# Moving half of the later adaLN modulation products from VectorE accumulation to TensorE, with matching changes to row buffers and column reduction

A Trainium2 kernel in Tile, reviewed for correctness before it was run.

## The reference

~~~python
import jax
import jax.numpy as jnp
from jax import lax
import numpy as np
D_MODEL = 1024
BATCH = 1
SEQ = 256
DEPTH = 1
D_MIX = D_MODEL
D_ATT = D_MIX // 2
ATT_HEAD_DIM = 64
ATT_HEADS = D_ATT // ATT_HEAD_DIM
D_MLSTM = D_MIX - D_ATT
MLSTM_HEADS = 4
MLSTM_HEAD_DIM = D_MLSTM // MLSTM_HEADS
IN_WIDTH = 3 * D_ATT + 4 * D_MLSTM + 2 * MLSTM_HEADS
MOBA_BLOCK = 256
MOBA_TOPK = 3
MOBA_Q_CHUNK = 32
ROPE_THETA = 10000.0
MLSTM_CHUNK = 128
CONV_WIDTH = 4
N_GROUPS = 4
EXPERTS_PER_GROUP = 8
N_EXPERTS = N_GROUPS * EXPERTS_PER_GROUP
TOP_K_EXPERTS = 2
D_EXPERT = 512
MOE_BLOCK_ROWS = 256
NORM_EPS = 1e-6
NEG_INF = -1e30
kernel_name = "hymba_moba_mlstm_hmoe_layer"
def rms_norm(x, g):
    xf = x.astype(jnp.float32)
    y = xf * lax.rsqrt(jnp.mean(xf * xf, axis=-1, keepdims=True) + NORM_EPS)
    return (y * g.astype(jnp.float32)).astype(x.dtype)
def head_rms_norm(h, g, n_heads):
    b, s, w = h.shape
    hf = h.astype(jnp.float32).reshape(b, s, n_heads, w // n_heads)
    hf = hf * lax.rsqrt(jnp.mean(hf * hf, axis=-1, keepdims=True) + NORM_EPS)
    return (hf.reshape(b, s, w) * g.astype(jnp.float32)).astype(h.dtype)
def modulate(x, g, shift, scale):
    return rms_norm(x, g) * (1.0 + scale[:, None, :]) + shift[:, None, :]
def split_heads(t, n_heads):
    b, s, w = t.shape
    return t.reshape(b, s, n_heads, w // n_heads).transpose(0, 2, 1, 3)
def merge_heads(t):
    b, h, s, d = t.shape
    return t.transpose(0, 2, 1, 3).reshape(b, s, h * d)
def rope(t, positions):
    half = t.shape[-1] // 2
    inv_freq = ROPE_THETA ** (-jnp.arange(half, dtype=jnp.float32) / half)
    ang = positions.astype(jnp.float32)[:, None, :, None] * inv_freq
    cos, sin = jnp.cos(ang), jnp.sin(ang)
    tf = t.astype(jnp.float32)
    t1, t2 = tf[..., :half], tf[..., half:]
    return jnp.concatenate([t1 * cos - t2 * sin, t2 * cos + t1 * sin], axis=-1).astype(t.dtype)
def moba_attention(q, k, v):
    b, h, s, dh = q.shape
    nb = -(-s // MOBA_BLOCK)
    s_pad = nb * MOBA_BLOCK
    pad = ((0, 0), (0, 0), (0, s_pad - s), (0, 0))
    kb = jnp.pad(k, pad).reshape(b, h, nb, MOBA_BLOCK, dh)
    vb = jnp.pad(v, pad).reshape(b, h, nb, MOBA_BLOCK, dh)
    scale = dh ** -0.5
    k_mean = jnp.mean(kb.astype(jnp.float32), axis=3)
    gate = jnp.einsum('bhsd,bhnd->bhsn', q.astype(jnp.float32), k_mean)
    q_blk = jnp.arange(s) // MOBA_BLOCK
    past = jnp.arange(nb)[None, :] < q_blk[:, None]
    gate = jnp.where(past, gate, NEG_INF)
    topk = min(MOBA_TOPK, nb)
    _, sel = lax.top_k(gate, topk)
    sel_valid = sel < q_blk[:, None]
    nqc = s // MOBA_Q_CHUNK
    def to_chunks(t):
        t = t.reshape((b, h, nqc, MOBA_Q_CHUNK) + t.shape[3:])
        return jnp.moveaxis(t, 2, 0)
    bi = jnp.arange(b)[:, None, None]
    hi = jnp.arange(h)[None, :, None]
    def chunk(args):
        q_c, sel_c, valid_c, ci = args
        start = ci * MOBA_Q_CHUNK
        j = start // MOBA_BLOCK
        k_own = lax.dynamic_index_in_dim(kb, j, axis=2, keepdims=False)
        v_own = lax.dynamic_index_in_dim(vb, j, axis=2, keepdims=False)
        q_pos = start + jnp.arange(MOBA_Q_CHUNK)
        k_pos = j * MOBA_BLOCK + jnp.arange(MOBA_BLOCK)
        causal = k_pos[None, :] <= q_pos[:, None]
        qf = q_c.astype(jnp.float32) * scale
        s_own = jnp.where(causal, jnp.einsum('bhqd,bhkd->bhqk', qf, k_own.astype(jnp.float32)), NEG_INF)
        scores = [s_own]
        for r in range(topk):
            k_r = kb[bi, hi, sel_c[..., r]]
            s_r = jnp.einsum('bhqd,bhqkd->bhqk', qf, k_r.astype(jnp.float32))
            scores.append(jnp.where(valid_c[..., r, None], s_r, NEG_INF))
        s_all = jnp.stack(scores, axis=3)
        p = jax.nn.softmax(s_all.reshape(b, h, MOBA_Q_CHUNK, -1), axis=-1).reshape(s_all.shape)
        out = jnp.einsum('bhqk,bhkd->bhqd', p[..., 0, :], v_own.astype(jnp.float32))
        for r in range(topk):
            v_r = vb[bi, hi, sel_c[..., r]]
            out = out + jnp.einsum('bhqk,bhqkd->bhqd', p[..., r + 1, :], v_r.astype(jnp.float32))
        return out.astype(v.dtype)
    out = lax.map(chunk, (to_chunks(q), to_chunks(sel), to_chunks(sel_valid),
                          jnp.arange(nqc, dtype=jnp.int32)))
    return jnp.moveaxis(out, 0, 2).reshape(b, h, s, dh)
def mlstm_chunkwise(q, k, v, i_pre, f_pre):
    b, nh, s, dh = q.shape
    L = MLSTM_CHUNK
    nc = s // L
    q = q.reshape(b, nh, nc, L, dh)
    k = k.reshape(b, nh, nc, L, dh)
    v = v.reshape(b, nh, nc, L, dh)
    logf = jax.nn.log_sigmoid(f_pre).reshape(b, nh, nc, L)
    ig = i_pre.reshape(b, nh, nc, L)
    cum = jnp.cumsum(logf, axis=-1)
    a = cum[..., -1]
    g = a[..., None] - cum + ig
    m_loc = jnp.max(g, axis=-1)
    w = jnp.exp(g - m_loc[..., None])
    c_loc = jnp.einsum('bhcs,bhcse,bhcsd->bhced', w, v, k)
    n_loc = jnp.einsum('bhcs,bhcsd->bhcd', w, k)
    def step(carry, inp):
        c_st, n_st, m_st = carry
        a_c, m_loc_c, c_loc_c, n_loc_c = inp
        m_new = jnp.maximum(a_c + m_st, m_loc_c)
        s_prev = jnp.exp(a_c + m_st - m_new)
        s_loc = jnp.exp(m_loc_c - m_new)
        c_new = s_prev[..., None, None] * c_st + s_loc[..., None, None] * c_loc_c
        n_new = s_prev[..., None] * n_st + s_loc[..., None] * n_loc_c
        return (c_new, n_new, m_new), (c_st, n_st, m_st)
    init = (jnp.zeros((b, nh, dh, dh), jnp.float32),
            jnp.zeros((b, nh, dh), jnp.float32),
            jnp.zeros((b, nh), jnp.float32))
    xs = (jnp.moveaxis(a, 2, 0), jnp.moveaxis(m_loc, 2, 0),
          jnp.moveaxis(c_loc, 2, 0), jnp.moveaxis(n_loc, 2, 0))
    _, (c_prev, n_prev, m_prev) = lax.scan(step, init, xs)
    c_prev = jnp.moveaxis(c_prev, 0, 2)
    n_prev = jnp.moveaxis(n_prev, 0, 2)
    m_prev = jnp.moveaxis(m_prev, 0, 2)
    causal = jnp.tril(jnp.ones((L, L), dtype=bool))
    dmat = jnp.where(causal, cum[..., :, None] - cum[..., None, :] + ig[..., None, :], NEG_INF)
    inter = cum + m_prev[..., None]
    m_t = jnp.maximum(inter, jnp.max(dmat, axis=-1))
    s_qk = jnp.einsum('bhctd,bhcsd->bhcts', q, k) * jnp.exp(dmat - m_t[..., None])
    w_inter = jnp.exp(inter - m_t)
    num = (jnp.einsum('bhcts,bhcse->bhcte', s_qk, v)
           + w_inter[..., None] * jnp.einsum('bhced,bhctd->bhcte', c_prev, q))
    den = jnp.sum(s_qk, axis=-1) + w_inter * jnp.einsum('bhcd,bhctd->bhct', n_prev, q)
    h = num / jnp.maximum(jnp.abs(den), jnp.exp(-m_t))[..., None]
    return h.reshape(b, nh, s, dh)
def causal_conv(u, w, bias):
    ch = u.shape[-1]
    out = lax.conv_general_dilated(u, w[:, None, :], window_strides=(1,),
                                   padding=[(CONV_WIDTH - 1, 0)],
                                   dimension_numbers=('NWC', 'WIO', 'NWC'),
                                   feature_group_count=ch)
    return out + bias
def hier_moe(h, w_rg, b_rg, w_re, b_re, w1, w3, w2):
    t, d = h.shape
    gp = jax.nn.softmax((h @ w_rg + b_rg).astype(jnp.float32), axis=-1)
    g_w, g_idx = lax.top_k(gp, 1)
    el = (h @ w_re + b_re).astype(jnp.float32).reshape(t, N_GROUPS, EXPERTS_PER_GROUP)
    el_sel = jnp.take_along_axis(el, g_idx[:, :, None], axis=1)[:, 0]
    ep = jax.nn.softmax(el_sel, axis=-1)
    e_w, e_loc = lax.top_k(ep, TOP_K_EXPERTS)
    weights = g_w * e_w / jnp.sum(e_w, axis=-1, keepdims=True)
    expert_id = g_idx * EXPERTS_PER_GROUP + e_loc
    n_assign = t * TOP_K_EXPERTS
    flat_e = expert_id.reshape(-1)
    flat_w = weights.reshape(-1)
    flat_tok = jnp.repeat(jnp.arange(t, dtype=jnp.int32), TOP_K_EXPERTS)
    order = jnp.argsort(flat_e)
    sorted_e = flat_e[order]
    counts = jnp.bincount(flat_e, length=N_EXPERTS)
    padded = ((counts + MOE_BLOCK_ROWS - 1) // MOE_BLOCK_ROWS) * MOE_BLOCK_ROWS
    pad_end = jnp.cumsum(padded)
    pad_start = pad_end - padded
    cnt_start = jnp.cumsum(counts) - counts
    dest = pad_start[sorted_e] + (jnp.arange(n_assign) - cnt_start[sorted_e])
    n_rows = n_assign + N_EXPERTS * MOE_BLOCK_ROWS
    n_blocks = n_rows // MOE_BLOCK_ROWS
    row_tok = jnp.zeros((n_rows,), jnp.int32).at[dest].set(flat_tok[order])
    row_w = jnp.zeros((n_rows,), jnp.float32).at[dest].set(flat_w[order])
    block_e = jnp.minimum(jnp.searchsorted(pad_end, jnp.arange(n_blocks) * MOE_BLOCK_ROWS, side='right'),
                          N_EXPERTS - 1)
    xs = h[row_tok].reshape(n_blocks, MOE_BLOCK_ROWS, d)
    def expert_block(args):
        xb, e = args
        return (jax.nn.silu(xb @ w1[e]) * (xb @ w3[e])) @ w2[e]
    ys = lax.map(expert_block, (xs, block_e)).reshape(n_rows, d)
    ys = ys * row_w[:, None].astype(h.dtype)
    return jnp.zeros((t, d), h.dtype).at[row_tok].add(ys)
def setup_inputs(seed: int = 0) -> dict:
    key = jax.random.key(seed)
    ks = jax.random.split(key, 24)
    def nrm(k, shape, scale):
        return jax.random.normal(k, shape, jnp.float32) * scale
    x = nrm(ks[0], (BATCH, SEQ, D_MODEL), 1.0)
    c = nrm(ks[1], (BATCH, D_MODEL), 1.0)
    positions = (jnp.arange(SEQ, dtype=jnp.int32)[None, :]
                 + jax.random.randint(ks[2], (BATCH, 1), 0, 1024, dtype=jnp.int32))
    w_ada = nrm(ks[3], (DEPTH, D_MODEL, 6 * D_MODEL), 0.5 * D_MODEL ** -0.5)
    b_ada = nrm(ks[4], (DEPTH, 6 * D_MODEL), 0.02)
    norm1_g = 1.0 + nrm(ks[5], (DEPTH, D_MODEL), 0.02)
    w_in = nrm(ks[6], (DEPTH, D_MODEL, IN_WIDTH), D_MODEL ** -0.5)
    b_gate = jnp.concatenate([
        nrm(ks[7], (DEPTH, MLSTM_HEADS), 0.1),
        jnp.linspace(3.0, 6.0, MLSTM_HEADS, dtype=jnp.float32)[None, :]
        + nrm(ks[8], (DEPTH, MLSTM_HEADS), 0.1)], axis=-1)
    conv_w = nrm(ks[9], (DEPTH, CONV_WIDTH, 2 * D_MLSTM), CONV_WIDTH ** -0.5)
    conv_b = nrm(ks[10], (DEPTH, 2 * D_MLSTM), 0.02)
    attn_out_g = 1.0 + nrm(ks[11], (DEPTH, D_ATT), 0.02)
    mlstm_out_g = 1.0 + nrm(ks[12], (DEPTH, D_MLSTM), 0.02)
    w_out = nrm(ks[13], (DEPTH, D_MIX, D_MODEL), D_MIX ** -0.5)
    norm2_g = 1.0 + nrm(ks[14], (DEPTH, D_MODEL), 0.02)
    w_rg = nrm(ks[15], (DEPTH, D_MODEL, N_GROUPS), D_MODEL ** -0.5)
    b_rg = nrm(ks[16], (DEPTH, N_GROUPS), 0.01)
    w_re = nrm(ks[17], (DEPTH, D_MODEL, N_EXPERTS), D_MODEL ** -0.5)
    b_re = nrm(ks[18], (DEPTH, N_EXPERTS), 0.01)
    w1 = nrm(ks[19], (DEPTH, N_EXPERTS, D_MODEL, D_EXPERT), D_MODEL ** -0.5)
    w3 = nrm(ks[20], (DEPTH, N_EXPERTS, D_MODEL, D_EXPERT), D_MODEL ** -0.5)
    w2 = nrm(ks[21], (DEPTH, N_EXPERTS, D_EXPERT, D_MODEL), D_EXPERT ** -0.5)
    norm_f_g = 1.0 + nrm(ks[22], (D_MODEL,), 0.02)
    return {"x": x, "c": c, "positions": positions, "w_ada": w_ada, "b_ada": b_ada,
            "norm1_g": norm1_g, "w_in": w_in, "b_gate": b_gate, "conv_w": conv_w,
            "conv_b": conv_b, "attn_out_g": attn_out_g, "mlstm_out_g": mlstm_out_g,
            "w_out": w_out, "norm2_g": norm2_g, "w_rg": w_rg, "b_rg": b_rg,
            "w_re": w_re, "b_re": b_re, "w1": w1, "w3": w3, "w2": w2, "norm_f_g": norm_f_g}
def reference(x, c, positions, w_ada, b_ada, norm1_g, w_in, b_gate, conv_w, conv_b,
              attn_out_g, mlstm_out_g, w_out, norm2_g, w_rg, b_rg, w_re, b_re,
              w1, w3, w2, norm_f_g):
    b, s, d = x.shape
    offs = [D_ATT, 2 * D_ATT, 3 * D_ATT, 3 * D_ATT + 2 * D_MLSTM,
            3 * D_ATT + 3 * D_MLSTM, 3 * D_ATT + 4 * D_MLSTM]
    for l in range(DEPTH):
        mod = jax.nn.silu(c) @ w_ada[l] + b_ada[l]
        sh1, sc1, g1, sh2, sc2, g2 = jnp.split(mod, 6, axis=-1)
        h = modulate(x, norm1_g[l], sh1, sc1)
        proj = h @ w_in[l]
        q_a, k_a, v_a, qk_m, v_m, o_m, gates = jnp.split(proj, offs, axis=-1)
        qa = rope(split_heads(q_a, ATT_HEADS), positions)
        ka = rope(split_heads(k_a, ATT_HEADS), positions)
        attn = merge_heads(moba_attention(qa, ka, split_heads(v_a, ATT_HEADS)))
        attn = head_rms_norm(attn, attn_out_g[l], ATT_HEADS)
        qk_m = jax.nn.silu(causal_conv(qk_m, conv_w[l], conv_b[l]))
        q_m, k_m = jnp.split(qk_m, 2, axis=-1)
        gates = gates.astype(jnp.float32) + b_gate[l].astype(jnp.float32)
        i_pre = jnp.transpose(gates[..., :MLSTM_HEADS], (0, 2, 1))
        f_pre = jnp.transpose(gates[..., MLSTM_HEADS:], (0, 2, 1))
        hm = mlstm_chunkwise(split_heads(q_m, MLSTM_HEADS).astype(jnp.float32),
                             split_heads(k_m, MLSTM_HEADS).astype(jnp.float32) * MLSTM_HEAD_DIM ** -0.5,
                             split_heads(v_m, MLSTM_HEADS).astype(jnp.float32),
                             i_pre, f_pre)
        hm = head_rms_norm(merge_heads(hm), mlstm_out_g[l], MLSTM_HEADS)
        hm = (hm * jax.nn.sigmoid(o_m.astype(jnp.float32))).astype(x.dtype)
        y = jnp.concatenate([attn.astype(x.dtype), hm], axis=-1) @ w_out[l]
        x = x + g1[:, None, :] * y
        h2 = modulate(x, norm2_g[l], sh2, sc2)
        moe = hier_moe(h2.reshape(b * s, d), w_rg[l], b_rg[l], w_re[l], b_re[l],
                       w1[l], w3[l], w2[l]).reshape(b, s, d)
        x = x + g2[:, None, :] * moe
    return rms_norm(x, norm_f_g)
_drawn_inputs = setup_inputs
def setup_inputs(seed=0):
    import zlib
    import numpy as np
    out = dict(_drawn_inputs(seed))
    spreads = {}
    factors = {'norm1_g': 8.0,
     'conv_b': 26.945,
     'attn_out_g': 8.0,
     'mlstm_out_g': 8.0,
     'norm2_g': 5.484,
     'b_rg': 8.0,
     'b_re': 8.0,
     'norm_f_g': 8.139}
    for name, (base, spread) in spreads.items():
        noise = np.random.default_rng([zlib.crc32(name.encode()), seed]).standard_normal(out[name].shape)
        drawn = base * np.exp(spread * noise) if base else spread * noise
        out[name] = jnp.asarray(drawn.astype(out[name].dtype))
    for name, factor in factors.items():
        out[name] = (out[name] * factor).astype(out[name].dtype)
    return out
~~~

## The kernel before

This version passed the check below.

Parts that the change does not touch are left out, as marked.

~~~python
import math
from contextlib import ExitStack
import concourse.bass as bass
import concourse.tile as tile
from concourse import mybir
from concourse.bass import ds
from concourse._compat import with_exitstack
F32 = mybir.dt.float32
F32R = mybir.dt.float32r
I32 = mybir.dt.int32
U32 = mybir.dt.uint32
AF = mybir.ActivationFunctionType
OP = mybir.AluOpType
AX = mybir.AxisListType
D = 1024
S = 256
NE = 32
NQ = NE // 4
CAP = 32
EPS = 1e-6
NEG = -1e30
OVQ = 6
CDEL = 2
LAST = [(0, 256), (256, 128), (384, 128)]
CLAST = 7
MLS = (0, 1, 2, 3)
CT = (3, 5)
PIN = 24
WARM = 28
MACS = (2, 2, 1, 0)
SLOTS = 23
KEEP = 9
@with_exitstack
def tile_hybrid_layer(
    ctx: ExitStack,
    tc: tile.TileContext,
    x: bass.AP,
    pos: bass.AP,
    colp: bass.AP,
    wada: bass.AP,
    win: bass.AP,
    wout: bass.AP,
    wexp: bass.AP,
    out: bass.AP,
):
    nc = tc.nc
    V, A, G, T = nc.vector, nc.scalar, nc.gpsimd, nc.tensor
    parp = ctx.enter_context(tc.tile_pool(name="par", bufs=1))
    ringp = ctx.enter_context(tc.tile_pool(name="ring", bufs=1))
    cst = ctx.enter_context(tc.tile_pool(name="cst", bufs=1))
    wk = ctx.enter_context(tc.tile_pool(name="wk", bufs=1))
    ps = ctx.enter_context(tc.tile_pool(name="ps", bufs=1, space=bass.MemoryType.PSUM))
    def pacc(name):
        return ps.tile([128, 512], F32, name=name, tag="acc", bufs=4)
    def psm(name):
        return ps.tile([128, 512], F32, name=name, tag="sm", bufs=2)
    def pA(name):
        return ps.tile([128, 512], F32, name=name, tag="A", bufs=1)
    def pY(name):
        return ps.tile([128, 512], F32, name=name, tag="Y", bufs=1)
    def u2(name, shape=(128, 512), dt=F32):
        return wk.tile(list(shape), dt, name=name, tag="u2", bufs=6)
    def small(name, shape, dt=F32):
        return cst.tile(list(shape), dt, name=name)
    colt = parp.tile([128, 96], F32, name="colt")
    nc.sync.dma_start(colt, colp[:, 0:96])
    xt = small("xt", [128, 2, D])
    post = small("post", [128, 2], I32)
    nc.scalar.dma_start(post, pos)
    c_col = colt[:, 0:8]
    n1g = colt[:, 8:16]
    n2g = colt[:, 16:24]
    gain = colt[:, 24:32]
    convb = colt[:, 32:40]
    bada = colt[:, 40:88]
    nfc = colt[:, 88:96]
    srcs = {"a": wada, "i": win, "o": wout, "e": wexp}
    subs = [("i", j, 2 * m + k) for m in range(4) for j in (1, 0, 2) for k in range(2)]
    subs += [("i", j, k) for j in (3, 4, 6, 5) for k in range(8)]
    subs += [("o", j, 4 * h + k) for h in range(2) for j in range(2) for k in range(4)]
    def both(kind, j):
        return [(kind, j, 0), (kind, j, 1)]
    order = []
    for m in range(4):
        order += [("a", 2 + m // 2, m % 2)] + [("i", j, (m - 1) // 2, (m - 1) % 2) for j in (0, 2) if m > 1]
        order += [("a", m // 2, m % 2)] + [("i", j, m // 2, m % 2) for j in ((1, 0, 2), (1,), (1,), (1, 0, 2))[m]]
    ah = [("a", j, h) for j in range(4, 10) for h in range(2)]
    ih = [("i", j, h) for j in (3, 4, 6, 5) for h in range(2)] + [("o", 0, 0), ("o", 1, 0)]
    for a_, i_ in zip(ah, ih):
        order += [a_, i_]
    order += ah[len(ih):] + [("o", 0, 1), ("o", 1, 1)] + both("a", 10) + both("a", 11)
    for e in range(0, NE, 4):
        order += [("e", 3 * (e + i) + j, h) for j in range(2) for h in range(2) for i in range(4)]
        order += [("e", 3 * (e + i) + 2, h) for h in range(2) for i in range(4)]
    chunks = {}
    nissued = [0]
    floating = set()
    def behind(i):
        ins = i.ins
        prev = next((x for x in reversed(nc.cur_bb.bb.instructions)
                     if x is not ins and x.engine == ins.engine and x.name not in floating), None)
        if prev is None:
            return
        tc.add_manual_dep(ins, prev.name, mybir.DependencyInfo(mybir.DependencyClass.NoSync,
                                                               mybir.DependencyReason.DATA), reason="order")
# ... lines 106 to 111 left out
    def issue():
# ... lines 113 to 120 left out
        t = ringp.tile([128, 2048], F32, name=f"w{kind}{j}_{h}", tag="w", bufs=SLOTS)
# ... lines 122 to 143 left out
    def fill():
        while nissued[0] < len(order) and (live[0] + keep[0] < SLOTS or order[nissued[0]][3:] == (1,)):
            issue()
    def big(name, shape, dt=F32):
# ... lines 148 to 150 left out
        return ringp.tile(list(shape), dt, name=name, tag="w", bufs=SLOTS)
# ... lines 152 to 157 left out
    nrow = [0]
    def arow(n=512):
        i = nrow[0] % 3
        nrow[0] += 1
        return rowb[:, i * 512:i * 512 + n]
    fill()
    def wt(kind, j, k):
        n = 1024 if kind == "e" else 512
        per = 2048 // n
        return chunks[kind, j, k // per][:, (k % per) * n:(k % per + 1) * n]
# ... lines 168 to 184 left out
    def take(kind, j, k):
        assert subs[nused[0]] == (kind, j, k)
        nused[0] += 1
        split_to(nused[0])
        return parts.pop((kind, j, k))
    def ahead():
        split_to(nused[0] + 3)
# ... lines 192 to 195 left out
    G.affine_select(ident, ident, [[-1, 128]], OP.not_equal, 1.0, base=0, channel_multiplier=1)
    ones = small("ones", [128, 128])
    V.memset(ones, 1.0)
    gsel = small("gsel", [128, 8])
    V.tensor_reduce(gsel, ident.rearrange("p (g i) -> p i g", g=4)[:, 0:8], AX.X, OP.add)
    misc = big("misc", [128, 2048])
    cmask = misc[:, 512:640]
# ... lines 203 to 208 left out
    us = small("us", [128, 128])
    G.affine_select(us, ones, [[1, 128]], OP.is_gt, 0.0, base=0, channel_multiplier=-1)
    G.memset(cmask, 0.0)
    G.affine_select(cmask, cmask, [[-1, 128]], OP.is_ge, NEG, base=0, channel_multiplier=1)
    G.memset(nsel, 0.0)
    G.affine_select(nsel, nsel, [[-1, 4], [0, 128]], OP.not_equal, 1.0, base=0, channel_multiplier=1)
    iot = small("iot", [128, CAP])
    G.iota(iot, [[1, CAP]], base=1, channel_multiplier=0, allow_small_or_imprecise_dtypes=True)
    ion32 = iot[:, 0:NE]
    ionf = small("ionf", [128, 8])
    G.iota(ionf, [[1, 8]], base=0, channel_multiplier=0, allow_small_or_imprecise_dtypes=True)
    vaug = wk.tile([128, 2, 4, 130], F32, name="vaug", tag="s4", bufs=2)
    V.memset(vaug[:, :, :, 128:130], 1.0)
    posf = small("posf", [128, 2])
    invf = rowt[:, 44:76]
    rt = u2("rt")
    ang, kq, sh_, ch_ = [rt[:, i * 64:(i + 1) * 64].rearrange("p (t f) -> p t f", t=2) for i in range(4)]
    c1 = 6.28125
# ... lines 227 to 252 left out
        y = small(name + "_y", [128, n])
        q = small(name + "_q", [128, n])
        V.tensor_scalar(y.bitcast(I32), v.bitcast(I32), -0.5, 1597463007.0, op0=OP.mult, op1=OP.add)
        for _ in range(3):
            V.tensor_tensor(q, y, y, OP.mult)
            V.scalar_tensor_tensor(q, q, -0.5, v, op0=OP.mult, op1=OP.mult)
            V.scalar_tensor_tensor(y, q, 1.5, y, op0=OP.add, op1=OP.mult)
        return y
    def transpose2(src, kk, p):
        for j in range(2):
            for t in range(2):
                T.transpose(p[:, j * 256 + t * 128:j * 256 + t * 128 + 128],
                            src[:, t, (2 * kk + j) * 128:(2 * kk + j + 1) * 128], ident)
    xT = big("xT", [128, 8, S])
    hh = big("hh", [128, 8, S], F32R)
    hl = big("hl", [128, 8, S], F32R)
    pinned[0] = True
    wp = pA("warm")
    def fillers(n):
        for _ in range(n):
            P(T.transpose(wp[:, 0:128], ident, ident))
    fillers(WARM)
    xps = [pacc(f"tp{kk}") for kk in range(4)]
    for kk in range(4):
        transpose2(xt, kk, xps[kk])
    def x_evac(eng, kk):
        dst, src = xT[:, 2 * kk:2 * kk + 2], xps[kk].rearrange("p (j n) -> p j n", j=2)
        P(V.tensor_copy(dst, src) if eng is V else A.activation(dst, src, AF.Copy))
    ss1 = small("ss1", [128, 2])
    epsb = small("epsb", [128, 1])
    V.memset(epsb, EPS)
    P(A.activation(ss1[:, 0:1], epsb, AF.Sqrt))
    for t in range(2):
        P(A.activation(hl[:, 4 * t:4 * t + 4].rearrange("p k n -> p (k n)"), xt[:, t], AF.Square,
                       accum_out=ss1[:, t:t + 1]))
    v1 = small("v1", [128, 2])
    r1 = small("r1", [128, 2])
    q1 = small("q1", [128, 2])
    rd = u2("rd", [128, 2, 128])
    R1 = u2("R1", [128, 256])
    behind(A.activation(q1, ss1, AF.Sqrt, scale=1.0 / D, bias=epsb))
    def norm1_scale():
        P(V.tensor_scalar(v1, ss1, 1.0 / D, EPS, op0=OP.mult, op1=OP.add))
        P(V.reciprocal(r1, q1))
        P(V.tensor_tensor(q1, r1, r1, OP.mult))
        P(V.scalar_tensor_tensor(q1, q1, -0.5, v1, op0=OP.mult, op1=OP.mult))
        P(V.scalar_tensor_tensor(r1, q1, 1.5, r1, op0=OP.add, op1=OP.mult))
    def norm1_rows():
        p = psm("rp")
        for t in range(2):
            P(A.activation(rd[:, t], ident, AF.Copy, scale=r1[:, t:t + 1]))
            P(T.matmul(p[:, t * 128:(t + 1) * 128], ones, rd[:, t], start=True, stop=True))
        P(A.activation(R1, p[:, 0:256], AF.Copy))
    modc = small("modc", [128, 48])
    macs = []
    rada = {}
    def mac1(j, k):
        if k == 0:
            rada[j] = arow()
        r, w = rada[j], wt("a", j, k)
        if k == 0:
            i = V.tensor_scalar(r, w, cs[:, 0:1], None, op0=OP.mult)
        else:
            i = V.scalar_tensor_tensor(r, w, cs[:, k:k + 1], r, op0=OP.mult, op1=OP.add)
        behind(i)
        if k % 4 == 3:
            done()
        if k == 7:
            pend.append((j, nstep[0]))
    pend = []
    nstep = [0]
    def cols(wait=0, last=9):
        while pend and pend[0][1] + wait <= nstep[0] and pend[0][0] <= last:
            j = pend.pop(0)[0]
            ada_cols(j, rada[j])
    todo = [(j, k) for j in range(4, 10) for k in range(8)]
    def mac(n):
        nstep[0] += 1
        cols(CDEL, CLAST)
        for _ in range(n):
            if todo:
                mac1(*todo.pop(0))
    def ada_cols(j, r, pf=psm):
        p = pf("modp")
        for b in range(4):
            T.matmul(p[:, b:b + 1], r[:, b * 128:(b + 1) * 128], ones[:, 0:1], start=True, stop=True)
        i = V.tensor_tensor(modc[:, 4 * j:4 * j + 4], p[:, 0:4], bada[:, 4 * j:4 * j + 4], OP.add)
        floating.add(i.ins.name)
    def ada_half(j, h):
        p = psm("adap")
        w = chunks["a", j, h].rearrange("p (k n) -> p k n", k=8)
        for kk in range(2):
            for g in range(4):
                k = 4 * kk + g
                P(T.matmul(p[32 * g:32 * g + 32, 0:256], cs[:, k:k + 1].to_broadcast([128, 32]), w[:, k],
                           start=kk == 0, stop=kk == 1))
        done()
        r = arow(256)
        P(V.tensor_copy(r, p[:, 0:256]))
        return j, h, p, r
    def ada_half_cols(half):
        j, h, p, r = half
        for b in range(2):
            P(T.matmul(p[:, 256 + b:257 + b], r[:, b * 128:(b + 1) * 128], gsel[:, 0:1], start=True, stop=True))
        c0 = 4 * j + 2 * h
        P(V.tensor_tensor(modc[:, c0:c0 + 2], p[:, 256:258], bada[:, c0:c0 + 2], OP.add))
    def ada_pe(j, pf):
        p = pf("adap")
        for kk in range(2):
            for g in range(4):
                behind(T.matmul(p[32 * g:32 * g + 32, :], cs[:, 4 * kk + g:4 * kk + g + 1].to_broadcast([128, 32]),
                                wt("a", j, 4 * kk + g), start=kk == 0, stop=kk == 1))
            done()
        r = u2(f"ada{j}")
        A.activation(r, p, AF.Copy)
        return r
    def ada_bcast(j, r, dst, pf=psm, pin=lambda i: i):
        p = pf("gbp")
        pin(T.matmul(p, gsel[:, 0:1].to_broadcast([128, 128]), r, start=True, stop=False))
        for b in range(4):
            pin(T.matmul(p[:, b * 128:(b + 1) * 128], bada[:, 4 * j + b:4 * j + b + 1].to_broadcast([128, 128]), ident,
                         start=False, stop=b == 3))
        A.activation(dst, p, AF.Copy)
    def row_bcast(c, dst, pf=psm):
        p = pf("gbp")
        for b in range(4):
            T.matmul(p[:, b * 128:(b + 1) * 128], c[:, b:b + 1].to_broadcast([128, 128]), ident,
                     start=True, stop=True)
        A.activation(dst, p, AF.Copy)
    a1 = small("a1", [128, 8])
    def mod_a1(m):
        sl = slice(2 * m, 2 * m + 2)
        P(V.scalar_tensor_tensor(a1[:, sl], modc[:, 8 + 2 * m:10 + 2 * m], 1.0, n1g[:, sl],
                                 op0=OP.add, op1=OP.mult))
    def mod_scale(m):
        for k in range(2 * m, 2 * m + 2):
            P(V.scalar_tensor_tensor(xT[:, k], xT[:, k], a1[:, k:k + 1], R1, op0=OP.mult, op1=OP.mult))
    def mod_shift(m):
        for k in range(2 * m, 2 * m + 2):
            P(A.activation(hh[:, k], xT[:, k], AF.Identity, bias=modc[:, k:k + 1]))
            P(A.activation(xT[:, k], xT[:, k], AF.Identity, bias=modc[:, k:k + 1]))
    def mod_lo(k):
        P(V.tensor_tensor(hl[:, k], xT[:, k], hh[:, k].bitcast(F32), OP.subtract))
    G.memset(wg32, 0.0)
    x_evac(V, 0)
    norm1_scale()
    x_evac(V, 1)
    half = ada_half(2, 0)
    fillers(4)
    norm1_rows()
    ada_half_cols(half)
    mod_a1(0)
    half = ada_half(0, 0)
    fillers(4)
    mod_scale(0)
    split_to(2)
    ada_half_cols(half)
    fillers(8)
    mod_shift(0)
    x_evac(A, 2)
    x_evac(A, 3)
    def ip(p, j, k):
        wh, wl = take("i", j, k)
        ahead()
        ts = [(t, slice(t * 128, (t + 1) * 128)) for t in range(2)]
        for t, tt in ts:
            P(T.matmul(p[t], hh[:, k, tt], wh, start=k == 0, stop=False))
            P(T.matmul(p[t], hh[:, k, tt], wl, start=False, stop=False))
        for t, tt in ts:
            P(T.matmul(p[t], hl[:, k, tt], wh, start=False, stop=k == 7))
    def cvk(p, j, k):
        wh, wl = take("i", j, k)
        ahead()
        for c in range(4):
            o = p[c // 2][:, (c % 2) * 256:(c % 2 + 1) * 256]
            cc = slice(c * 128, (c + 1) * 128)
            T.matmul(o, wh[:, cc], hh[:, k], start=k == 0 and c % 2 == 0, stop=False)
            T.matmul(o, wh[:, cc], hl[:, k], start=False, stop=False)
            T.matmul(o, wl[:, cc], hh[:, k], start=False, stop=k == 7 and c % 2 == 1)
    pk = [pacc("pk0"), pacc("pk1")]
    pq = [pacc("pq0"), pacc("pq1")]
    pv = [pA("pv0"), pY("pv1")]
    for m in range(3):
        j, h = (m + 1) // 2, (m + 1) % 2
        mod_lo(2 * m)
        mod_lo(2 * m + 1)
        if m == 0:
            rope_angles()
            rope_tables()
# ... lines 442 to 457 left out
    gt = small("gt", [128, 2, 8])
    gp = psm("gp")
    for kk in range(2):
        for g in range(4):
            T.matmul(gp[32 * g:32 * g + 32, 0:256], wg32[:, 4 * kk + g], xT[:, 4 * kk + g],
                     start=kk == 0, stop=kk == 1)
    gr = u2("gr", [128, 256])
    V.tensor_copy(gr, gp[:, 0:256])
    ropd = big("ropd", [128, 2, D])
# ... lines 467 to 470 left out
    v_sb = wk.tile([128, 2, 512], F32, name="v_sb", tag="s4", bufs=2)
    def rope(p, dst, t):
        src = p.rearrange("p (h c f) -> p h c f", h=8, c=2)
        dv = dst[:, t].rearrange("p (h c f) -> p h c f", h=8, c=2)
        b = u2("ropeb")
        bv = b.rearrange("p (h c f) -> p h c f", h=8, c=2)
        for c in range(2):
# ... lines 478 to 482 left out
    def qk_transpose(src, dst):
        for t in range(2):
            p = psm("qkt")
            for b in range(4):
                T.transpose(p[:, b * 128:(b + 1) * 128], src[:, t, b * 128:(b + 1) * 128], ident)
            A.activation(dst[:, :, t * 128:(t + 1) * 128], p.rearrange("p (b n) -> p b n", b=4), AF.Copy)
    for k in range(6, 8):
        ip(pk, 1, k)
        mac(2)
    gp2 = psm("gp2")
    for t in range(2):
        T.matmul(gp2[:, t * 8:t * 8 + 8], gr[:, t * 128:(t + 1) * 128], gsel, start=True, stop=True)
    V.tensor_tensor(gt, gp2[:, 0:16].rearrange("p (t n) -> p t n", t=2),
                    rowt[:, None, 0:8].to_broadcast([128, 2, 8]), OP.add)
# ... lines 497 to 507 left out
    for k in range(6, 8):
        ip(pq, 0, k)
        mac(2)
    qk_transpose(k_r, kT)
    for t in range(2):
# ... lines 513 to 522 left out
    def gate_rows():
        pf = pA("pf")
        T.matmul(pf[:, 0:4], uu[:, 0:128], nlf[:, 0], start=True, stop=True)
        T.matmul(pf[:, 4:8], ones, nlf[:, 0], start=True, stop=False)
        T.matmul(pf[:, 4:8], uu[:, 0:128], nlf[:, 1], start=False, stop=True)
        V.tensor_copy(nF, pf[:, 0:8].rearrange("p (t n) -> p t n", t=2))
        V.scalar_tensor_tensor(nrc, gt[:, :, 0:4], -1.0, nF, op0=OP.mult, op1=OP.subtract)
        pr = pY("pr")
        T.matmul(pr[0:4, 0:256], nlf[:, 0], uu, start=True, stop=False)
        T.matmul(pr[0:4, 128:256], nlf[:, 1], uu[:, 0:128], start=False, stop=False)
        T.matmul(pr[0:4, 0:128], gt[:, 0, 0:4], ident, start=False, stop=False)
        T.matmul(pr[0:4, 128:256], gt[:, 1, 0:4], ident, start=False, stop=True)
        V.tensor_scalar(mrow, pr[0:4, 0:256], 0.0, None, op0=OP.max)
        V.tensor_tensor_scan(mr, mrow, mrow, 0.0, op0=OP.max, op1=OP.max)
# ... lines 537 to 542 left out
    def attn_s(h):
        p = psm("s_ps")
        b, o = h // 2, 64 * (h % 2)
        for t in range(2):
            T.matmul(p[:, t * 128:t * 128 + 128 * (t + 1)], qT[o:o + 64, b, t * 128:(t + 1) * 128],
                     kT[o:o + 64, b, 0:128 * (t + 1)], start=True, stop=True)
        dg = p.rearrange("p (b n) -> p b n", b=4)[:, 0:3:2, :]
        V.tensor_tensor(dg, dg, cmask[:, None, :].to_broadcast([128, 2, 128]), OP.add)
        V.tensor_reduce(mx[:, h, 0:1], p[:, 0:128], AX.X, OP.max)
        V.tensor_reduce(mx[:, h, 1:2], p[:, 128:384], AX.X, OP.max)
        V.tensor_scalar(mx[:, h], mx[:, h], -0.125, None, op0=OP.mult)
        e = u2("ex", [128, 384])
        for t in range(2):
            A.activation(e[:, t * 128:t * 128 + 128 * (t + 1)], p[:, t * 128:t * 128 + 128 * (t + 1)], AF.Exp,
                         scale=0.125, bias=mx[:, h, t:t + 1], accum_out=rs[:, h, t:t + 1])
        att[h] = e
    def attn_t(h):
        e = att[h]
        p = pA("pt_ps")
        for b in range(3):
            T.transpose(p[:, b * 128:(b + 1) * 128], e[:, b * 128:(b + 1) * 128], ident)
        pt = u2("ptT", [128, 384])
        A.activation(pt, p[:, 0:384], AF.Copy)
        att[h] = pt
    def attn_pv(h):
        if h % 4 == 0:
            pvt[0] = pY("pv_ps")
        pt = att.pop(h)
        o = (h % 4) * 64
        p = pvt[0]
        vs = slice(h * 64, h * 64 + 64)
        T.matmul(p[:, o:o + 64], pt[:, 0:128], v_sb[:, 0, vs], start=True, stop=True)
        T.matmul(p[:, 256 + o:256 + o + 64], pt[:, 128:256], v_sb[:, 0, vs], start=True, stop=False)
        T.matmul(p[:, 256 + o:256 + o + 64], pt[:, 256:384], v_sb[:, 1, vs], start=False, stop=True)
    def attn_raw(g):
        p = pvt[0].rearrange("p (t n) -> p t n", t=2)
        A.activation(cat[:, :, g * 256:(g + 1) * 256], p, AF.Copy)
    def attn_fin():
# ... lines 581 to 583 left out
        for t in range(2):
            sq = u2("sq")
            A.activation(sq, cat[:, t, 0:512], AF.Square)
            V.tensor_reduce(ms[:, t], sq.rearrange("p (h f) -> p h f", h=8), AX.X, OP.add)
# ... lines 588 to 602 left out
            u = p[c // 2][:, (c % 2) * 256:(c % 2 + 1) * 256]
            for s_ in range(1, 4):
                V.scalar_tensor_tensor(cv[:, ch, s_:], u[:, 0:S - s_], convw[:, 3 - s_, ch:ch + 1],
                                       cv[:, ch, s_:], op0=OP.mult, op1=OP.add)
    em = small("em", [128, 2, 4])
    def em_cols():
        pmc = pY("pmc")
        for t in range(2):
            T.transpose(pmc[:, t * 4:t * 4 + 4], mr[:, t * 128:(t + 1) * 128], ident[0:4, 0:4])
        behind(V.tensor_tensor(em, nF, pmc[:, 0:8].rearrange("p (t n) -> p t n", t=2), OP.subtract))
        A.activation(em, em, AF.Exp)
    SP = {}
    def ml_e(h):
        pm = pA("mb_ps")
        T.matmul(pm[:, 0:256], nsel[:, h], mr, start=True, stop=True)
        e = u2("ee", [128, 384])
        A.activation(e[:, 0:256], pm[:, 0:256], AF.Relu, bias=nrc[:, 0, h:h + 1])
        A.activation(e[:, 256:384], pm[:, 128:256], AF.Relu, bias=nrc[:, 1, h:h + 1])
        A.activation(e, e, AF.Exp, scale=-1.0)
        for b in (0, 2):
            G.affine_select(e[:, b * 128:b * 128 + 128], e[:, b * 128:b * 128 + 128], [[1, 128]], OP.is_ge, 0.0,
                            base=0, channel_multiplier=-1)
        SP[h] = e
    def ml_s(h):
        p = psm("ms_ps")
        T.matmul(p[:, 0:256], cv[:, 4 + h, 0:128], cv[:, h, :], start=True, stop=True)
        T.matmul(p[:, 256:384], cv[:, 4 + h, 128:256], cv[:, h, 128:256], start=True, stop=True)
        V.scalar_tensor_tensor(SP[h], p[:, 0:384], 128.0 ** -0.5, SP[h], op0=OP.mult, op1=OP.mult)
    g1b = wk.tile([128, D], F32, name="g1b", tag="g1b")
    side = [lambda: attn_s(0), lambda: attn_s(1)]
    def t_then_s(h):
        attn_t(h)
        if h + 2 < 8:
            attn_s(h + 2)
    def pv_then_fin(h):
        attn_pv(h)
        if h % 4 == 3:
            attn_raw(h // 4)
        if h == 7:
            attn_fin()
    for h in range(8):
        side.append(lambda h=h: t_then_s(h))
        side.append(lambda h=h: pv_then_fin(h))
    def step():
        if side:
            side.pop(0)()
    gate_rows()
    pc = [pacc("pc0"), pacc("pc1")]
    for k in range(8):
        cvk(pc, 3, k)
        step()
        mac(MACS[0])
    conv(pc, 3)
    step()
    cols()
    row_bcast(modc[:, 16:20], g1b[:, 0:512])
    pc = [pacc("pc0"), pacc("pc1")]
    for k in range(8):
        cvk(pc, 4, k)
        step()
        mac(MACS[1])
    conv(pc, 4)
    while side:
        step()
    free()
    cols(last=5)
    row_bcast(modc[:, 20:24], g1b[:, 512:1024])
    A.activation(cv[:, 0:4], cv[:, 0:4], AF.Silu)
    A.activation(cv[:, 4:8], cv[:, 4:8], AF.Silu)
    po = [pacc("po0"), pacc("po1")]
    em_cols()
    for k in range(8):
        ip(po, 6, k)
        if k % 2 == 0:
            ml_e(k // 2)
        mac(MACS[2])
    free()
    for t in range(2):
        A.activation(cat[:, t, 512:1024], po[t], AF.Tanh, scale=0.5)
        G.tensor_scalar(cat[:, t, 512:1024], cat[:, t, 512:1024], 0.5, 0.5, op0=OP.mult, op1=OP.add)
    ch_hi = big("cath", [128, 8, S], F32R)
    ch_lo = big("catl", [128, 8, S], F32R)
    def cat_t(kk):
        p = psm("ct")
        transpose2(cat, kk, p)
        for j in range(2):
            k = 2 * kk + j
            src = p[:, j * 256:(j + 1) * 256]
            A.activation(ch_hi[:, k], src, AF.Copy, scale=gain[:, k:k + 1])
        for j in range(2):
            k = 2 * kk + j
            src = p[:, j * 256:(j + 1) * 256]
            V.scalar_tensor_tensor(ch_lo[:, k], src, gain[:, k:k + 1], ch_hi[:, k].bitcast(F32),
                                   op0=OP.mult, op1=OP.subtract)
    pvm = [pacc("pvm0"), pacc("pvm1")]
    for k in range(8):
        ip(pvm, 5, k)
        if k in MLS:
            ml_s(MLS.index(k))
        if k in CT:
            cat_t(CT.index(k))
        mac(MACS[3])
    free(3, 0)
    for t in range(2):
        A.activation(vaug[:, t, :, 0:128], pvm[t].rearrange("p (h f) -> p h f", h=4), AF.Copy)
    nsb = wk.tile([128, 4, 2, 130], F32, name="nsb", tag="s4", bufs=2)
    def ml_pv(h):
        sp = SP.pop(h)
        p = pY("mpv")
        T.matmul(p[:, 0:129], sp[:, 0:128], vaug[:, 0, h, 0:129], start=True, stop=True)
        T.matmul(p[:, 256:385], sp[:, 128:256], vaug[:, 0, h, 0:129], start=True, stop=False)
        T.matmul(p[:, 256:385], sp[:, 256:384], vaug[:, 1, h, 0:129], start=False, stop=True)
        A.activation(nsb[:, h, :, 0:129], p.rearrange("p (t n) -> p t n", t=2)[:, :, 0:129], AF.Copy)
    for h in range(4):
        ml_pv(h)
    pout = [[pacc("op00"), pacc("op01")], [pacc("op10"), pacc("op11")]]
    def op_k(n, k):
        wh, wl = take("o", n, k)
        ahead()
        for t in range(2):
            tt = slice(t * 128, (t + 1) * 128)
            T.matmul(pout[n][t], ch_hi[:, k, tt], wh, start=k == 0, stop=False)
            T.matmul(pout[n][t], ch_hi[:, k, tt], wl, start=False, stop=False)
            T.matmul(pout[n][t], ch_lo[:, k, tt], wh, start=False, stop=k == 7)
    cols()
    mms = small("mms", [128, 4, 2])
    den = small("den", [128, 4, 2])
    dneg = small("dneg", [128, 4, 2])
    V.tensor_scalar(dneg, nsb[:, :, :, 128], -1.0, None, op0=OP.mult)
    V.tensor_tensor(den, nsb[:, :, :, 128], dneg, OP.max)
    V.tensor_tensor(den, den, em.rearrange("p t h -> p h t"), OP.max)
    V.reciprocal(den, den)
    for t in range(2):
        sqm = u2("sqm")
        sqv = sqm.rearrange("p (h f) -> p h f", h=4)
        A.activation(sqv, nsb[:, :, t, 0:128], AF.Square)
        V.tensor_reduce(mms[:, :, t], sqv, AX.X, OP.add)
    V.tensor_tensor(mms, mms, den, OP.mult)
    V.tensor_tensor(mms, mms, den, OP.mult)
    V.tensor_scalar(mms, mms, 1.0 / 128, EPS, op0=OP.mult, op1=OP.add)
    ym = rsqrt(mms.rearrange("p h t -> p (h t)"), "rm")
    V.tensor_tensor(den, den, ym.rearrange("p (h t) -> p h t", h=4), OP.mult)
    for h in range(4):
        for t in range(2):
            o = cat[:, t, 512 + h * 128:512 + (h + 1) * 128]
            V.scalar_tensor_tensor(o, nsb[:, h, t, 0:128], den[:, h, t:t + 1], o, op0=OP.mult, op1=OP.mult)
    a2 = small("a2", [128, 8])
    V.scalar_tensor_tensor(a2, modc[:, 32:40], 1.0, n2g, op0=OP.add, op1=OP.mult)
    s2 = modc[:, 24:32]
    wrs = u2("wrs", [128, 8, 36])
    V.tensor_tensor(wrs, wr, a2[:, :, None].to_broadcast([128, 8, 36]), OP.mult)
    for k in range(4):
        op_k(0, k)
    for k in range(4):
        op_k(1, k)
    r10 = ada_pe(10, pA)
    r11 = ada_pe(11, pY)
    pcr = pA("pcr")
    for k in range(8):
        T.matmul(pcr[:, 0:36], s2[:, k:k + 1].to_broadcast([128, 128]), wr[:, k], start=k == 0, stop=k == 7)
    rn2 = small("rn2", [128, 2])
    lgb = small("lgb", [128, 36])
    V.tensor_tensor(lgb, pcr[:, 0:36], rowt[:, 8:44], OP.add)
    free(1, 0)
    cat_t(2)
    cat_t(3)
    behind(A.activation(rn2[:, 0:1], epsb, AF.Sqrt))
    free()
    x1T = big("x1T", [128, 8, S])
    ss2 = small("ss2", [128, 2, 3])
    def resid(n, t):
        ns = slice(n * 512, (n + 1) * 512)
        y = u2("oy")
        V.tensor_tensor(y, pout[n][t], g1b[:, ns], OP.mult)
        V.tensor_tensor(xt[:, t, ns], xt[:, t, ns], y, OP.add)
        A.activation(u2("scr"), xt[:, t, ns], AF.Square, accum_out=ss2[:, t, n:n + 1])
    def x1_t(n, t):
        p = psm("x1p")
        for j in range(4):
            T.transpose(p[:, j * 128:(j + 1) * 128], xt[:, t, (4 * n + j) * 128:(4 * n + j + 1) * 128], ident)
# ... lines 783 to 799 left out
    def x1_a(t):
        x1p.append([psm("x1p"), pacc("x1q")])
        for c in range(2):
            for j in range(2):
# ... lines 804 to 806 left out
    def x1_b(t, c):
# ... lines 808 to 811 left out
        A.activation(x1T[:, 4 + 2 * c:6 + 2 * c, t * 128:(t + 1) * 128],
                     x1p[t][c][:, 0:256].rearrange("p (j n) -> p j n", j=2), AF.Copy)
    scr1 = u2("scr")
    y1 = []
    for t in range(2):
# ... lines 817 to 827 left out
        if t == 0:
            x1_t(0, 0)
            x1_t(0, 1)
            x1_a(0)
        y1.append(u2("oy"))
        for c in range(2):
            resid1(t, c)
# ... lines 835 to 853 left out
    g2b = wk.tile([128, D], F32, name="g2b", tag="g1b")
# ... lines 855 to 890 left out
    pp = pY("pp")
    T.matmul(pp[:, 0:32], us, mk[:, 0], start=True, stop=True)
    T.matmul(pp[:, 32:64], ones, mk[:, 0], start=True, stop=False)
    T.matmul(pp[:, 32:64], us, mk[:, 1], start=False, stop=True)
    posm = small("posm", [128, 2, NE])
    V.scalar_tensor_tensor(posm, pp[:, 0:64].rearrange("p (t n) -> p t n", t=2), 1.0, mk,
                           op0=OP.add, op1=OP.mult)
    gsb = u2("gsb", [128, 2, 2, 4, CAP])
    gwb = u2("gwb", [128, 2, 2, 128])
    free()
    xgt = big("xgt", [128, 2, 8, 128])
# ... lines 902 to 913 left out
    def gather(q, kk):
        p = psm("xg_ps")
        for k in range(4 * kk, 4 * kk + 4):
            for t in range(2):
                T.matmul(p[:, (k % 4) * 128:(k % 4 + 1) * 128], xn[:, t, k * 128:(k + 1) * 128],
                         gsb[:, q % 2, t], start=t == 0, stop=t == 1)
        for k in range(4 * kk, 4 * kk + 4):
            src = p[:, (k % 4) * 128:(k % 4 + 1) * 128]
            if kk == 0:
                A.activation(xgb[q % 2][:, k], src, AF.Identity, scale=a2[:, k:k + 1], bias=s2[:, k:k + 1])
            else:
                V.tensor_scalar(xgb[q % 2][:, k], src, a2[:, k:k + 1], s2[:, k:k + 1],
                                op0=OP.mult, op1=OP.add)
    def gather2(m):
        ps_ = [psm("xg_ps"), pacc("xg_pt")]
        for k in range(2 * m, 2 * m + 2):
            for t in range(2):
                behind(T.matmul(ps_[k % 2][:, 0:128], xn[:, t, k * 128:(k + 1) * 128],
                                gsb[:, 0, t], start=t == 0, stop=t == 1))
        for k in range(2 * m, 2 * m + 2):
            src = ps_[k % 2][:, 0:128]
            if k % 2 == 0:
                A.activation(xgb[0][:, k], src, AF.Identity, scale=a2[:, k:k + 1], bias=s2[:, k:k + 1])
            else:
                V.tensor_scalar(xgb[0][:, k], src, a2[:, k:k + 1], s2[:, k:k + 1], op0=OP.mult, op1=OP.add)
    select(0)
    gather2(0)
    gather2(1)
    for t in range(2):
        behind(T.matmul(pp[:, 64:96], ones, mk[:, t], start=t == 0, stop=t == 1))
    gd = small("gd", [128, 2, 4])
    V.tensor_tensor(gd, gl, gm[:, :, 0:1].to_broadcast([128, 2, 4]), OP.subtract)
# ... lines 946 to 971 left out
    ysb = [wk.tile([128, D], F32, name=f"ysb{i}", tag="s4", bufs=2) for i in range(2)]
    sab = u2("sab", [128, 2, 256])
    acb = u2("acb", [128, 2, 256])
    htb = u2("htb", [128, 2, 256])
    pwb = u2("pwb", [128, 2, 256])
    acc = [None] * 4
    def slotw(q):
        p = psm("pw_ps")
        for t in range(2):
            T.transpose(p[:, t * 128:(t + 1) * 128], gwb[:, q % 2, t], ident)
# ... lines 982 to 993 left out
    def act(q):
# ... lines 995 to 997 left out
        for h in range(2):
            p = psm("ht_ps")
            for b in range(2):
                T.transpose(p[:, b * 128:(b + 1) * 128], acb[:, h, b * 128:(b + 1) * 128], ident)
            V.tensor_copy(htb[:, h], p[:, 0:256])
    def ffn2(q, c0, n):
        dh = c0 // 512
        py = psm("f2")
        for f in range(4):
            for i in range(4):
# ... lines 1008 to 1022 left out
    def overflow(ovc):
# ... lines 1024 to 1033 left out
        with tc.If(n > CAP):
            for kk in range(4):
                p = psm("ovt")
                transpose2(xn, kk, p)
                for j in range(2):
# ... lines 1039 to 1041 left out
            with tc.For_i(0, NE, 1) as ev:
# ... lines 1043 to 1047 left out
                for f in range(4):
# ... lines 1049 to 1061 left out
                    for dh in range(2):
                        G.dma_start(w2s, src[:, dh, f, :])
                        hs = slice(dh * 512, (dh + 1) * 512)
                        for t in range(2):
                            py = psm("ov2")
                            T.matmul(py, ac[:, t * 128:(t + 1) * 128], w2s, start=True, stop=True)
                            V.scalar_tensor_tensor(tm, py, wcol[:, t:t + 1], g2b[:, hs], op0=OP.mult, op1=OP.mult)
                            V.tensor_tensor(xn[:, t, hs], xn[:, t, hs], tm, OP.add)
    for q in range(NQ):
        if q == OVQ or q == NQ - 1:
            keep[0] += 3
        ffn1(q, 0)
        if q == 0:
# ... lines 1075 to 1080 left out
            slotw(0)
        else:
            for h in (1, 0):
                for t in range(2):
# ... lines 1085 to 1115 left out
        if q + 1 < NQ:
            ffn2(q, 0, 512)
            ffn2(q, 512, 512)
        else:
            for t in range(2):
                A.activation(otb[:, t, 512:1024], acc[2 * t + 1], AF.Copy)
# ... lines 1122 to 1130 left out
    for i, (c0, n) in enumerate(cols_[1:]):
        p = pA("xq2") if i == 2 else pacc(f"xq{i}")
        for t in range(2):
            T.matmul(p[:, t * n:(t + 1) * n], ident, otb[:, t, c0:c0 + n], start=t == 0, stop=False)
        xq.append([p[:, 0:n], p[:, n:2 * n]])
    y = ysb[(NQ - 1) % 2]
    def finish(i):
        c0, n = cols_[i]
        cs_ = slice(c0, c0 + n)
        for t in range(2):
            behind(T.matmul(xq[i][t], pwb[:, (NQ - 1) % 2, t * 128:(t + 1) * 128], y[:, cs_],
                            start=False, stop=i == 0 or t == 1))
        for t in range(2):
            A.activation(sqb[:, i, 0:n], xq[i][t], AF.Square, accum_out=sf[:, t, i:i + 1])
# ... lines 1145 to 1180 left out
def _layout(x, c, positions, w_ada, b_ada, norm1_g, w_in, b_gate, conv_w, conv_b, attn_out_g, mlstm_out_g,
# ... lines 1182 to 1203 left out
    row = np.concatenate([a(b_gate)[0], a(b_re)[0], a(b_rg)[0], inv])
    cols.append(np.broadcast_to(row, (128, 76)))
    return {
        "x": a(x)[0],
# ... lines 1208 to 1215 left out
def kernel(**inputs):
# ... lines 1217 to 1223 left out
    for name, v in _layout(**inputs).items():
        v = _np.ascontiguousarray(v)
        arrays[f"in_{name}_dram"] = v
        args.append(nc.dram_tensor(f"in_{name}_dram", v.shape, _mybir.dt.from_np(v.dtype), kind="ExternalInput").ap())
    args.append(nc.dram_tensor("out_0_dram", (1, S, D), F32, kind="ExternalOutput").ap())
    with _tile.TileContext(nc, schedule_with_timeline_sim=True) as tc:
        tile_hybrid_layer(tc, *args)
    r = _run(nc, [arrays], core_ids=[0])
    return r.results[0]["out_0_dram"]
~~~

## The change

The change relieves VectorE in the projection phase. Modulation blocks 7, 8 and 9 leave the `mac1` multiply-accumulate chain and are computed on TensorE by `ada_pe`, between the k steps of the output-gate projection. Each result is copied into one of the rotating `rowb` rows, and a matmul against `gsel` reduces the four partition groups to columns of `modc`. VectorE keeps blocks 4 to 6, now at one accumulate per k step in the two convolution loops.

~~~diff
--- before.py
+++ after.py
@@ -26,9 +26,9 @@
 MLS = (0, 1, 2, 3)
 CT = (3, 5)
 PIN = 24
 WARM = 28
-MACS = (2, 2, 1, 0)
+MACS = (1, 1, 0, 0)
 SLOTS = 23
 KEEP = 9
 @with_exitstack
 def tile_hybrid_layer(
@@ -324,19 +324,19 @@
     def cols(wait=0, last=9):
         while pend and pend[0][1] + wait <= nstep[0] and pend[0][0] <= last:
             j = pend.pop(0)[0]
             ada_cols(j, rada[j])
-    todo = [(j, k) for j in range(4, 10) for k in range(8)]
+    todo = [(j, k) for j in range(4, 7) for k in range(8)]
     def mac(n):
         nstep[0] += 1
         cols(CDEL, CLAST)
         for _ in range(n):
             if todo:
                 mac1(*todo.pop(0))
-    def ada_cols(j, r, pf=psm):
+    def ada_cols(j, r, pf=psm, one=None):
         p = pf("modp")
         for b in range(4):
-            T.matmul(p[:, b:b + 1], r[:, b * 128:(b + 1) * 128], ones[:, 0:1], start=True, stop=True)
+            T.matmul(p[:, b:b + 1], r[:, b * 128:(b + 1) * 128], (one or ones)[:, 0:1], start=True, stop=True)
         i = V.tensor_tensor(modc[:, 4 * j:4 * j + 4], p[:, 0:4], bada[:, 4 * j:4 * j + 4], OP.add)
         floating.add(i.ins.name)
     def ada_half(j, h):
         p = psm("adap")
@@ -355,16 +355,22 @@
         for b in range(2):
             P(T.matmul(p[:, 256 + b:257 + b], r[:, b * 128:(b + 1) * 128], gsel[:, 0:1], start=True, stop=True))
         c0 = 4 * j + 2 * h
         P(V.tensor_tensor(modc[:, c0:c0 + 2], p[:, 256:258], bada[:, c0:c0 + 2], OP.add))
+    late = []
+    def late_rows(j):
+        late.append((j, ada_pe(j, psm)))
+    def late_cols():
+        j, r = late.pop(0)
+        ada_cols(j, r, psm, gsel)
     def ada_pe(j, pf):
         p = pf("adap")
         for kk in range(2):
             for g in range(4):
                 behind(T.matmul(p[32 * g:32 * g + 32, :], cs[:, 4 * kk + g:4 * kk + g + 1].to_broadcast([128, 32]),
                                 wt("a", j, 4 * kk + g), start=kk == 0, stop=kk == 1))
             done()
-        r = u2(f"ada{j}")
+        r = arow() if j < 10 else u2(f"ada{j}")
         A.activation(r, p, AF.Copy)
         return r
     def ada_bcast(j, r, dst, pf=psm, pin=lambda i: i):
         p = pf("gbp")
@@ -674,9 +680,12 @@
     for k in range(8):
         ip(po, 6, k)
         if k % 2 == 0:
             ml_e(k // 2)
-        mac(MACS[2])
+        if k in (1, 4, 7):
+            late_rows(7 + k // 3)
+        if k in (2, 5):
+            late_cols()
     free()
     for t in range(2):
         A.activation(cat[:, t, 512:1024], po[t], AF.Tanh, scale=0.5)
         G.tensor_scalar(cat[:, t, 512:1024], cat[:, t, 512:1024], 0.5, 0.5, op0=OP.mult, op1=OP.add)
@@ -700,9 +709,10 @@
         if k in MLS:
             ml_s(MLS.index(k))
         if k in CT:
             cat_t(CT.index(k))
-        mac(MACS[3])
+        if k == 0:
+            late_cols()
     free(3, 0)
     for t in range(2):
         A.activation(vaug[:, t, :, 0:128], pvm[t].rearrange("p (h f) -> p h f", h=4), AF.Copy)
     nsb = wk.tile([128, 4, 2, 130], F32, name="nsb", tag="s4", bufs=2)
~~~

## The check

The check is the build for the chip, then a run in the instruction-level simulator with its race detector on. The run must end, and the outputs must be finite and agree with the reference within bounds. The ways it can end:

A. it passes
B. a data race: two accesses to the same memory (SBUF, PSUM or DRAM) that nothing orders, a PSUM bank conflict among them
C. a semaphore race: a wait that different increments can meet, or an increment or clear that is not ordered with a wait and can change what the wait sees
D. deadlock or hang: instructions wait on each other for ever, whether the build finds the cycle, the simulator stops, or the run times out
E. NaN or inf turns up in an output or on the way
F. wrong values: finite, but they differ from the reference by more than the check allows
G. a read of memory that was never written or still holds another tile's data, or an access out of bounds
H. the build refuses the kernel: no space, an operand or instruction that the hardware rules do not allow, or a check of the builder such as low-precision accumulation
I. the chip stops the program with an error

## The review, before the run

**Row buffers: the main risk.** `arow()` rotates over three rows (`i = nrow[0] % 3`). Blocks 4, 5 and 6 each take a row in `mac1` at `k == 0`. Blocks 7, 8 and 9 now each take one through `r = arow() if j < 10 else u2(...)`. If block 6 has row n, then 7 has n+1, 8 has n+2, and 9 has n+3, which is row n again. Block 6 must therefore be reduced by `ada_cols` before `late_rows(9)`.

When is block 6 reduced?
- The visible macs before the convolutions are `mac(2)` over k = 6, 7, twice. That makes 8, so block 4 is complete.
- `cvk(pc, 3, k)` runs 8 macs with `MACS[0] = 1`: block 5. The `cols()` after it retires block 5.
- `cvk(pc, 4, k)` runs 8 macs with `MACS[1] = 1`: block 6, whose `k == 7` falls on the very last step. `pend` gets `(6, nstep)`.
- The next call is `cols(last=5)`. Its condition `pend[0][0] <= last` is 6 <= 5, so block 6 stays pending.
- `mac` was the only other caller, through `cols(CDEL, CLAST)`. The change removed `mac` from both the `po` and the `pvm` loop, so nothing ticks there any more.
- The next call is the plain `cols()` after `op_k` is defined, past both loops.

Meanwhile `late_rows(7 + k // 3)` at k = 7 of the `po` loop is block 9, and its `A.activation(r, p, AF.Copy)` overwrites row n. Tile orders conflicting accesses in program order, so it raises no race and faithfully gives the later `ada_cols(6, rada[6])` block 9's data.

That call reduces with `ones`, while an `ada_pe` row holds each partial 32 times (`to_broadcast([128, 32])`). So `modc[:, 24:28]` becomes 32 × block 9's product plus block 6's bias. A modulation value is about 0.3, so the shift becomes about 10 over the first 512 features of `s2`. It feeds `pcr` (the router logits) and the expert inputs in `gather`. Routing and MoE outputs then differ far beyond rounding, but stay finite.

In the old code block 6 finished in the first convolution loop and was retired by the `cols()` after it, long before block 9 took its row.

One caveat: the j = 2, k = 6, 7 projection is in left-out lines. A `mac` there could finish block 6 early enough for the two-step delay to retire it. However, the visible counts match exactly both before (8+16+16+8 = 48) and after (8+8+8 = 24), which argues against extra calls.

**Checked and sound.**
- Reduction of late blocks: `gsel[:, 0]` is 1 at partitions 0, 32, 64 and 96, so each group counts once, as in `ada_half_cols`.
- Weight layout: `wt("a", j, k)` is the same for `mac1` and for the existing `ada_pe` uses (10, 11).
- PSUM flags: each g writes its own 32-partition quadrant with `start=kk == 0`. The Trainium skill's PSUM page says that a start clears bits per bank and quadrant, so groups do not disturb each other.
- PSUM slots: `adap` and `modp` alternate on `sm` (2 bufs), each evacuated by ACT or VectorE. `ml_e` uses A and `em_cols` uses Y.
- `u2` slots: the four live `ee` tiles hold four of six, and late rows avoid `u2`.
- Weight ring: `done()` still runs twice per block. With 14 live chunks the a7, a8 and a9 chunks are issued before use, and the expert stream is only delayed.
- Late indices: k = 1, 4, 7 give 7, 8, 9, each reduced before the next starts. `a2` reads blocks 8 and 9 after that.
- Semaphores: Tile generates all of them.
- `(one or ones)` depends on a tile object's truth value. That is a small build risk.

**Least trust:** row reuse between `rada[6]` and `late_rows(9)`.

A 0.09, B 0.01, C 0.00, D 0.02, E 0.01, F 0.83, G 0.01, H 0.03, I 0.00

Forecast: F

## The result

The version gave wrong values.

~~~text
output 0 (1, 256, 1024): relative error 1.284e+00 (under 2e-2 is asked for); farthest at (0, 141, 781): -42.931610107421875 for 69.86917877197266
~~~

## The repair

A later version passed the same check. Against the failing version:

~~~diff
--- before.py
+++ after.py
@@ -665,19 +665,19 @@
     pc = [pacc("pc0"), pacc("pc1")]
     for k in range(8):
         cvk(pc, 4, k)
         step()
         mac(MACS[1])
     conv(pc, 4)
     while side:
         step()
     free()
-    cols(last=5)
+    cols()
     row_bcast(modc[:, 20:24], g1b[:, 512:1024])
     A.activation(cv[:, 0:4], cv[:, 0:4], AF.Silu)
     A.activation(cv[:, 4:8], cv[:, 4:8], AF.Silu)
     po = [pacc("po0"), pacc("po1")]
     em_cols()
     for k in range(8):
         ip(po, 6, k)
         if k % 2 == 0:
             ml_e(k // 2)
~~~

## Why

The fault is a row buffer taken again while block 6 still waits in it. `arow()` rotates over three rows: `i = nrow[0] % 3`. Blocks 4, 5 and 6 take one row each in `mac1` at `k == 0`. Blocks 7, 8 and 9 now also take one each, through `r = arow() if j < 10 else u2(f"ada{j}")`. Block 9 therefore gets block 6's row.

By the printed `mac` calls:

1. The two `mac(2)` loops over k = 6, 7 give 8 products: block 4.
2. The loop with `cvk(pc, 3, k)` and `MACS[0]` = 1 gives 8 more: block 5. The `cols()` after it reduces that block.
3. The loop with `cvk(pc, 4, k)` and `MACS[1]` = 1 gives block 6, whose `k == 7` falls on the last trip. Block 6 goes onto `pend`.
4. `cols(last=5)` follows. Its test `pend[0][0] <= last` is 6 <= 5, so block 6 stays pending.
5. The `po` loop no longer calls `mac`, so `cols(CDEL, CLAST)` no longer runs there. At k = 7, `late_rows(7 + k // 3)` is block 9, and `A.activation(r, p, AF.Copy)` overwrites the row.
6. In the `pvm` loop at k = 0, `late_cols()` reduces block 9 correctly with `gsel`.
7. The plain `cols()` after `op_k` calls `ada_cols(6, rada[6])` on block 9's data.

Step 7 reduces with `ones`. An `ada_pe` row holds each partial sum on 32 partitions, from `to_broadcast([128, 32])`. So `modc[:, 24:28]` becomes 32 times block 9's product plus block 6's bias. Those columns are the first 512 features of `s2`.

The reference's weight scale makes a modulation product about 0.3, so the wrong shift is about 10. It enters the router through `pcr` and the expert inputs through `gather`. The expert outputs spread it to every feature, so a farthest error at feature 781 fits. The values stay finite, and a relative error of 1.284 is plausible. No run shows `modc` itself.

The old version finished block 6 in the first convolution loop and reduced it at the `cols()` there, so the row was free in time.

The repair is one line: `cols(last=5)` becomes `cols()`, whose default is `last=9`. Block 6 is then reduced before the `po` loop, so its row is read before block 9 writes it. This cures the cause; it does not silence the check. `row_bcast(modc[:, 20:24], ...)` below it needs only block 5 and is not affected.

The repair also settles the left-out lines. Only blocks 4 to 6 can be on `pend`, so changing the limit from 5 to 9 has an effect only if block 6 was pending there. That it made the check pass shows it was.

The other changed lines stand unchanged in the passing version: `ada_pe` on `psm`, the `gsel` reduction, `(one or ones)`, the new `MACS`, and the order of `late_rows` and `late_cols`. They are not wrong in themselves. Letting block 9 use a row outside the rotation should also work, if a buffer is free; not run.

## On a chip

Yes: the chip would compute the same wrong shift, because the overwrite comes before the read in the program's own order and no synchronisation is missing. This rests on the code; no chip run is shown.

## The review in hindsight

The review forecast F and named the cause that the repair confirms. The deciding step was to follow block 6 through each call of `cols`: "Its condition `pend[0][0] <= last` is 6 <= 5, so block 6 stays pending", joined to the count that gives block 9 the same row of three. It then checked which matrix reduces the row and arrived at the factor of 32.

It kept open whether a `mac` in left-out lines could let block 6 finish earlier. The printed totals, 48 before and 24 after, argued against that, and the repair has since closed it.

One small flaw: "With 14 live chunks" is stated without the count behind it. The forecast did not rest on it. The doubt over `(one or ones)` is closed as well, since the failing version ran and the passing one keeps the line.

## What to carry to other kernels

When a change adds users to a rotating buffer, list every taker in order, find the last read of each entry, and check that it comes before the slot is written again. When results are consumed from a deferred queue, check the limit of every call that drains it, and check what removed calls used to drain on the way. Tile's ordering does not protect a Python-level rotation inside one tile: the overwrite is ordered properly and the later reader simply gets the new data.
